# A change to a kernel

A Trainium2 kernel in raw Bass. Each change is traced through the code before it is run; then its result is given, and at the end why.

## The inputs

From the reference program:

~~~python
D_MODEL = 1024
BATCH = 1
SEQ = 512
DEPTH = 1
EPS = 1e-6
CHUNK = 128
SSD_INNER = D_MODEL
SSD_HEADDIM = 64
SSD_HEADS = SSD_INNER // SSD_HEADDIM
SSD_GROUPS = 2
SSD_STATE = 128
SSD_CONV = 4
SSD_CONV_DIM = SSD_INNER + 2 * SSD_GROUPS * SSD_STATE
LRU_WIDTH = D_MODEL
LRU_BLOCKS = 4
LRU_BLOCK = LRU_WIDTH // LRU_BLOCKS
LRU_CONV = 4
LRU_C = 8.0
RET_HEADS = 4
RET_QK_DIM = D_MODEL // (2 * RET_HEADS)
RET_V_DIM = D_MODEL // RET_HEADS
RET_WIDTH = RET_HEADS * RET_V_DIM
ROPE_BASE = 10000.0
FFN_DIM = 3 * D_MODEL
FFN_CONV = 3
N_BRANCHES = 3
IN_SPLITS = (SSD_INNER, SSD_CONV_DIM, SSD_HEADS, LRU_WIDTH, LRU_WIDTH,
             RET_HEADS * RET_QK_DIM, RET_HEADS * RET_QK_DIM, RET_WIDTH, RET_WIDTH,
             N_BRANCHES * D_MODEL)
IN_PROJ_DIM = sum(IN_SPLITS)
DEPTH_2 = 2
N_A_LAYERS = DEPTH_2 // 2
N_B_LAYERS = DEPTH_2 - N_A_LAYERS
D_FF = 2816
FFN_HALF = 0.5
MEM_TOKENS = 256
MEM_HEADS = 4
MEM_HEAD_DIM = 64
MEM_WIDTH = MEM_HEADS * MEM_HEAD_DIM
def setup_inputs(seed=0):
    out = dict(first_inputs(seed))
    for name, value in second_inputs(seed + 1).items():
        if name != "x":
            out[name + "_2"] = value
    return out
def setup_inputs(seed=0):
    import zlib
    import numpy as np
    out = dict(_drawn_inputs(seed))
    spreads = {}
    factors = {'ssd_conv_b': 2.708,
     'ssd_norm': 3.94,
     'lru_b_a': 8.0,
     'lru_b_i': 8.0,
     'norm_ffn': 2.726,
     'ffn_conv_b': 3.8,
     'mem_norm_g_2': 8.0,
     'g_mem_q_2': 8.0,
     'g_mem_k_2': 8.0,
     'g_q_lora_2': 8.0,
     'g_q_nope_2': 8.0,
     'g_q_rope_2': 8.0,
     'kv_norm_g_2': 8.0,
     'g_ckv_2': 8.0,
     'g_k_nope_2': 8.0,
     'g_k_rope_2': 8.0}
    for name, (base, spread) in spreads.items():
        noise = np.random.default_rng([zlib.crc32(name.encode()), seed]).standard_normal(out[name].shape)
        drawn = base * np.exp(spread * noise) if base else spread * noise
        out[name] = __import__('jax').numpy.asarray(drawn.astype(out[name].dtype))
    for name, factor in factors.items():
        out[name] = (out[name] * factor).astype(out[name].dtype)
    return out
~~~

## The kernel

This version passes the check below. Parts that the changes do not touch are left out, as marked.

~~~python
from contextlib import ExitStack
import numpy as np
import concourse.bass as bass
from concourse import mybir
F32 = mybir.dt.float32
F32R = mybir.dt.float32r
I32 = mybir.dt.int32
ALU = mybir.AluOpType
ACT = mybir.ActivationFunctionType
AX = mybir.AxisListType
P = 128
S = 512
D = 1024
DT = D // P
CH = S // P
EPS = 1e-6
KB = 8
RAW, HL = 4, 4
# ... lines 19 to 22 left out
KH = KB // 2
# ... lines 24 to 95 left out
def at(c, i, step):
    return c if i is None else i * step + c
# ... lines 98 to 122 left out
    def columns(self, k, side, which, e=None):
# ... lines 124 to 141 left out
        self.reg, self.per, self.bodies, self.base = reg, per, bodies, self.n
# ... lines 143 to 145 left out
def build(nc, A, out):
    with ExitStack() as ctx:
        def sb(stack, name, shape, dt=F32):
            return stack.enter_context(nc.sbuf_tensor(name, shape, dt))
        def sem(name):
            return ctx.enter_context(nc.semaphore(name))
# ... lines 152 to 163 left out
        tmp = sb(ctx, "tmp", [P, 4, S])
        cpad = sb(ctx, "cpad", [P, 2, S + 4])
        acc = sb(ctx, "acc", [P, S])
        rstd = sb(ctx, "rstd", [P, S])
# ... lines 168 to 172 left out
        with ExitStack() as one:
# ... lines 174 to 193 left out
            r1 = one.enter_context(ExitStack())
# ... lines 195 to 300 left out
        mem_vt1 = rstd[:].rearrange("p (a n) -> p a n", n=MEM)
        cq_hi, cq_lo = h_hi[:, 0:3], h_lo[:, 0:3]
        left, right = slice(0, H), slice(H, S)
        RAW_OF = {"b11": 0, "b21": 1, "t1": 2, "t3": 3, "c": 4, "t2": 5, "t4": 6}
        HIGH_OF = {"b11": 0, "b21": 1, "t1": 2, "t2": 3, "c": 4, "t3": 5, "t4": 6}
        class HalfProducts:
            def __init__(self, nth, before, after, x_of, raw, low, raw_b, low_b, room, rounds, gated, gated_hi, gated_lo):
                self.base, self.index, self.before, self.after = UNITS * nth, nth, before, after
                self.x_of, self.raw, self.low, self.raw_b, self.low_b = x_of, raw, low, raw_b, low_b
# ... lines 310 to 315 stand in the diff
                return self.raw[p][RAW_OF[kind]]
            def unit_low(self, kind, p):
                return self.low[p][RAW_OF[kind]]
            def unit_high(self, kind):
                place = 2 * (self.before.n + 4) + HIGH_OF[kind]
                return w_hi[:, place // 2 % HL, S * (place % 2):S * (place % 2) + S]
            def high_b(self):
                return w_hi[:, (self.before.n + 4) % HL].rearrange("p (a n) -> p a n", n=S)
            def unit_bank(self, p, which):
                t = self.before.t + KH
# ... lines 326 to 329 left out
        thirds = lambda *bufs: [r[:].rearrange("p k n -> p (k n)")[:, S * j:S * j + S] for r in bufs for j in range(3 * KH // 2)]
        def places(hi, lo, rsv_hi, rsv_lo):
            return {"a11": (hi, lo, 0, 0), "s3": (hi, lo, 0, H), "a12": (hi, lo, KH, 0), "a22": (hi, lo, KH, H),
                    "r1": (rsv_hi, rsv_lo, 0, 0), "s2": (rsv_hi, rsv_lo, 0, H), "v4": (rsv_hi, rsv_lo, 0, 2 * H)}
# ... lines 334 to 375 left out
        dve_step = sem("dve_step")
# ... lines 377 to 425 left out
        t1_loaded = [sem(f"t1_loaded{p}") for p in range(2)]
# ... lines 427 to 431 left out
        b_high = sem("b_high")
# ... lines 433 to 437 left out
        b_low = sem("b_low")
        c_low = sem("c_low")
        t1_low = sem("t1_low")
# ... lines 441 to 446 left out
        p5_done = sem("p5_done")
# ... lines 448 to 451 left out
        c21_taken = sem("c21_taken")
# ... lines 453 to 457 left out
        gate_scaled = sem("gate_scaled")
# ... lines 459 to 462 left out
        z_made = sem("z_made")
        z_squared = sem("z_squared")
        sums_made = sem("sums_made")
# ... lines 466 to 485 left out
        STEPS = [(mem_pairs, 0), (mem_pairs, 1), (mla_pairs, 0), (mem_pairs, 2), (mla_pairs, 1), (mem_pairs, 3)]
# ... lines 487 to 543 left out
        block = ctx.enter_context(nc.Block())
        @block.sync
        def _(sp):
            wst = A["wstream"]
            sp.dma_start(vec[:, 0:DT], A["vec"][:, 0:DT]).then_inc(gain_loaded, 16)
            sp.dma_start(raw[:, 0], wst[0]).then_inc(w_loaded[0], 16)
            for j in range(DT // 2):
                sp.dma_start(x[:, 2 * j:2 * j + 2], A["x"][:, 2 * j:2 * j + 2]).then_inc(x_loaded[j], 16)
            sp.dma_start(raw[:, 1], wst[1]).then_inc(w_loaded[1], 16)
            sp.dma_start(mats[:, 0:2], A["mats"][:, 0:2]).then_inc(ones_loaded, 16)
            sp.dma_start(mats[:, 2:], A["mats"][:, 2:]).then_inc(const_loaded, 16)
            sp.dma_start(vec[:, DT:], A["vec"][:, DT:]).then_inc(const_loaded, 16)
            for n in range(2, RAW):
                sp.dma_start(raw[:, n], wst[n]).then_inc(w_loaded[n], 16)
            def load(n, i=None):
                sp.wait_ge(panel_done, at(n + 1, i, RAW))
                src = wst[n + RAW] if i is None else wst[bass.ds(i * RAW + (n + RAW), 1)].rearrange("a p n -> (a p) n")
                sp.dma_start(raw[:, n % RAW], src).then_inc(w_loaded[n % RAW], 16)
            def loads(first, last):
                rounds = (last - first) // RAW
                if rounds > 1:
                    with sp.Fori(0, rounds) as i:
                        for n in range(first, first + RAW):
                            load(n, i)
                    first += rounds * RAW
                for n in range(first, last):
                    load(n)
            def unit_load(f, u, i=None):
                p = u % 2
# ... lines 573 to 583 stand in the diff
                if later:
                    sp.wait_ge(p7_done, f.nth(u - 1, i))
                sp.dma_start(f.unit_raw("t3", p), src[:, 2 * S:3 * S]).then_inc(t3_loaded[p], 16)
            loads(0, ST["mem0"].n + 4)
            unit_load(third, 0)
# ... lines 589 to 591 left out
            with sp.Fori(0, (UNITS - 2) // 2) as i:
# ... lines 593 to 595 left out
            sp.wait_ge(mla_pairs.scored, mla_pairs.count(mla_pairs.steps - 1, 1))
# ... lines 597 to 599 left out
            with sp.Fori(0, (UNITS - 2) // 2) as i:
# ... lines 601 to 603 left out
            for t in range(DT):
                sp.wait_ge(posted, ST["s1b_out"].s + t + 1)
                sp.dma_start(out[:, t], x[:, t]).then_inc(out_stored, 16)
            sp.wait_ge(out_stored, 16 * DT)
        @block.gpsimd
        def _(pool):
            def split_run(run):
                first, last = POOL_RUNS[run]
                def one(n, i=None):
                    pool.wait_ge(hi_ready, at(n + 1, i, RAW))
                    nc.gpsimd.tensor_tensor(lows(n), raw[:, n % RAW], w_hi[:, n % HL].bitcast(F32), ALU.subtract)\
                        .then_inc(lo_by_pool, 1)
                def beside(n):
# ... lines 617 to 620 left out
                    nc.gpsimd.tensor_tensor(by_tile(w_hi[:, n % HL]), by_tile(raw[:, n % RAW]),
                                            by_tile(w_hi[:, n % HL]).bitcast(F32), ALU.subtract).then_inc(lo_by_pool, 1)
# ... lines 623 to 652 left out
            def unit_sums(f, u, i=None):
                p = u % 2
                src = A["pairs"][f.base + u] if i is None else A["pairs"][bass.ds(i * 2 + (f.base + u), 1)].rearrange("a p n -> (a p) n")
                pool.wait_ge(t1_loaded[p], f.landed(u, i))
                pool.dma_start(f.unit_raw("t1", p), src[:, 2 * S:3 * S], accum_op=ALU.add).then_inc(t1_summed[p], 16)
                pool.wait_ge(t3_loaded[p], f.landed(u, i))
                pool.dma_start(f.unit_raw("t3", p), src[:, 3 * S:4 * S], accum_op=ALU.add).then_inc(t3_summed[p], 16)
# ... lines 660 to 678 left out
        def _(pe):
# ... lines 680 to 690 left out
            def bank_free(t, i=None, step=0):
                if t >= BANKS:
                    pe.wait_ge(drained, at(t - BANKS + 1, i, step))
            def tile_part(n, t, hi, lo, part, parts, ktiles, i=None, nstep=0, tstep=0, ready=None, cols=S, more=None,
                          between=None, order=None):
                if n == 0:
                    pe.wait_ge(head_lo, 1)
                else:
                    pe.wait_ge(lo_of(n), at(split_count(n), i, nstep))
# ... lines 700 to 715 left out
            def small_tile(n, t, hi, lo, ready=None):
                pe.wait_ge(lo_of(n), split_count(n))
                bank_free(t)
                for k in range(KB):
                    if ready:
                        pe.wait_ge(ready[0], ready[1](k))
                    both = w_hi[:, n % HL, k * P:(k + 1) * P]
# ... lines 723 to 725 left out
            def gemm(name, hi, lo, ready=None, ktiles=KB, groups=None, in_second=None, more=None,
                     between=None, order=None, during=None):
                st, parts = ST[name], -(-ktiles // KB)
                def body(i, o):
                    first = i is not None or o == 0
                    for b in range(4):
                        for part in range(parts):
# ... lines 733 to 735 left out
                            tile_part(st.n + (4 * o + b) * parts + part, st.t + 4 * o + b, hi, lo, part, parts, ktiles,
                                      i, 4 * parts, 4, ready if start else None, more=more if start else None,
                                      between=between if start else (KB // 2, in_second) if in_second and i is None and o == 0 and b == 1
# ... lines 739 to 838 left out
            for j in range(DT):
                tile_part(st.n + j, st.t + j, u_hi, u_lo, 0, 1, KB, ready=(u_ready, lambda k: k + 1) if j == 0 else None,
                          between=(4, first_sum) if j == 2 else None)
# ... lines 842 to 1087 left out
            def middle(j):
                if j == 5:
                    first_values(1)
                if j < 6:
                    first_scores(j - 2)
                if 3 <= j < 7:
                    first_turned(j - 3, 0)
                if j == 7:
                    first_values(3)
            for j in range(2, 9):
                conv_part(ST["conv"], j, middle=(lambda: middle(j)) if j < 8 else None)
# ... lines 1099 to 1102 left out
            def seven_products(f, out):
                def half_products(kind, x, u, which, first, ks=range(KH)):
                    hi, lo, tile, col0 = f.x_of[x]
                    dst, cols = f.unit_bank(u % 2, which), slice(col0, col0 + H)
                    for k in ks:
                        sl = slice(P * k, P * k + P)
                        w1, w0 = f.unit_high(kind)[:, sl], f.unit_low(kind, u % 2)[:, sl]
                        x1, x0 = hi[:, tile + k, cols], lo[:, tile + k, cols]
                        start = first and k == 0
                        nc.tensor.matmul(dst, w1, x1, start=start, stop=False, skip_group_check=not first)
                        nc.tensor.matmul(dst, w1, x0, start=False, stop=False, skip_group_check=not first)
                        mm = nc.tensor.matmul(dst, w0, x1, start=False, stop=k == KH - 1, skip_group_check=not first)
                    return mm
                Z1, Z2, Z3 = range(3)
                def fourth(u, i=None):
                    pe.wait_ge(t4_low, f.nth(u + 1, i))
                    pe.wait_ge(c22_taken, f.nth(u + 1, i))
                    half_products("t4", "a22", u, Z1, False).then_inc(p4_done, 1)
                def from_sixth(u, i=None, middle=None):
# ... lines 1122 to 1152 stand in the diff
                    pe.wait_ge(drained, t + KH + 2)
                    half_products("b21", "a12", 0, Z3, True, most)
                    pe.wait_ge(t1_low, f.nth(1))
                    pe.wait_ge(drained, t + KH + 3)
                    half_products("t1", "r1", 0, Z2, True, most)
                    pe.wait_ge(x_low, x0 + 4 * KH - 3)
                    half_products("b11", "a11", 0, Z1, True, (KH - 1,)).then_inc(p1_done, 1)
                    pe.wait_ge(x_low, x0 + 4 * KH - 2)
                    half_products("b21", "a12", 0, Z3, True, (KH - 1,)).then_inc(p2_done, 1)
                    pe.wait_ge(x_low, x0 + 4 * KH - 1)
                    half_products("t1", "r1", 0, Z2, True, (KH - 1,)).then_inc(p5_done, 1)
                    pe.wait_ge(x_low, x0 + 4 * KH)
                    from_sixth(0, middle=late_sum)
                first_unit()
                unit(1)
                with pe.Fori(0, f.rounds) as i:
                    for u in (2, 3):
                        unit(u, i)
                for u in range(2 + 2 * f.rounds, UNITS):
                    unit(u)
                pe.wait_ge(c21_taken, f.nth(UNITS - 1))
                gemm(out, f.gated_hi, f.gated_lo, (mid_split, lambda k: f.base + k + 1), F2, between=(KH, lambda: fourth(UNITS - 1)))
# ... lines 1175 to 1331 left out
            gemm("wo1", h_hi, h_lo, (mla_pairs.pv_taken, lambda k: min(k + 1, MLA_HEADS)),
                 more=(mem_pairs.pv_taken, lambda k: mem_pairs.t0 + k - MLA_HEADS + 1 if k >= MLA_HEADS else 0),
                 between=(2, lambda: pair_values(len(STEPS) - 1)), order=(0, 1, 2, 3, 6, 7, 4, 5), groups=(0, 1))
            seven_products(last, "s1b_out")
        @block.scalar
        def _(act):
            norms, aux = [0], [0]
            def high(n, i=None, step=0):
# ... lines 1340 to 1342 left out
                act.wait_ge(w_loaded[r], at(16 * (n // RAW + 1), i, 4 * step))
                if n >= HL:
                    act.wait_ge(panel_done, at(n - HL + 1, i, step))
# ... lines 1346 to 1348 left out
            def drain(n, t, dst, i=None, step=0, tstep=0, func=ACT.Copy, rows=slice(0, P), cols=S, bias=0.0, scale=1.0, src=None):
                act.wait_ge(panel_done, at(n + 1, i, step))
                src = bank(t) if src is None else src
                nc.scalar.activation(dst, src[rows, 0:cols], func, bias=bias, scale=scale).then_inc(drained, 1)
            def stage_slot(s, i=None, step=0):
                if s >= 2:
                    act.wait_ge(posted, at(s - 1, i, step))
                return stage[:, s % 2]
# ... lines 1357 to 1585 left out
            for j in range(DT):
# ... lines 1587 to 1591 left out
                drain(st.n + j, st.t + j, rope_in[j % 4])
            st = ST["ret"]
            def g_drain(j):
                k = st.n + g_panel(j)
                split(k + 1)
                drain(k, st.t + g_tile(j), sgl[:, j], func=ACT.Silu)
            def gate2_drain(c):
                k = st.n + gate2_panel(c)
                split(k + 1)
                drain(k, st.t + gate2_tile(c), qk[:, c // 2 + 4 * (c % 2)], func=ACT.Sigmoid)
# ... lines 1602 to 1643 left out
            gates("f1_in", ACT.Gelu_apprx_tanh,
                  lambda c, i: act.wait_ge(conv_done, at(CV["f1_in"] + c + 1, i, 2)), lambda: root_and_split("f1_in"))
            gemm("f1_out", to_stage("f1_out"), parts=3)
            def silus(name, first=None):
                gates(name, ACT.Silu, lambda c, i: act.wait_ge(drained, at(ST[name].t + 2 * c + 1, i, 4)), first)
# ... lines 1649 to 1685 left out
            def seven_products(f, out):
                def half_high(kind, high, u, i=None):
                    nc.scalar.activation(f.unit_high(kind), f.unit_raw(kind, u % 2), ACT.Copy).then_inc(high, 1)
                def high_b(u, i=None):
                    act.wait_ge(b_loaded[u % 2], f.landed(u, i))
                    if u:
                        act.wait_ge(p2_done, f.nth(u, i))
                    nc.scalar.activation(f.high_b(), f.raw_b[u % 2], ACT.Copy).then_inc(b_high, 1)
                def high_t1(u, i=None):
                    act.wait_ge(t1_summed[u % 2], f.landed(u, i))
                    if u:
                        act.wait_ge(p5_done, f.nth(u, i))
                    half_high("t1", t1_high, u)
                def high_t2(u, i=None):
                    act.wait_ge(t2_made, f.nth(u + 1, i))
                    if u:
                        act.wait_ge(p6_done, f.nth(u, i))
                    half_high("t2", t2_high, u)
                def high_c(u, i=None):
                    act.wait_ge(c_loaded[u % 2], f.landed(u, i))
                    if u:
                        act.wait_ge(p3_done, f.nth(u, i))
                    half_high("c", c_high, u)
# ... lines 1709 to 1713 left out
                def high_t4(u, i=None):
                    act.wait_ge(t4_made, f.nth(u + 1, i))
                    if u:
                        act.wait_ge(p4_done, f.nth(u, i))
                    half_high("t4", t4_high, u)
                def unit_gate(u, i=None):
                    if u:
                        act.wait_ge(c21_taken, f.nth(u + 1, i))
                    else:
                        act.wait_ge(gate_scaled, f.index + 1)
                    nc.scalar.activation(tmp[:, u % 2], tmp[:, u % 2], ACT.Silu).then_inc(gate_done, 1)
                def halved(q):
                    k = q // 2
                    if q % 2 == 0:
                        act.wait_ge(sums_made, 3 * (KH * f.index + k) + 1)
                        nc.scalar.activation(x_hi[:, k], z_room(q), ACT.Copy).then_inc(x_high, 1)
                        return
                    act.wait_ge(sums_made, 3 * (KH * f.index + k) + 2)
                    nc.scalar.activation(s_hi[:, k, 0:S], tmp[:, 2], ACT.Copy).then_inc(x_high, 1)
# ... lines 1733 to 1742 stand in the diff
                def squared(q):
                    nc.scalar.activation(cpad[:, q % 2, 4:], x[:, PAIRED[q]], ACT.Square).then_inc(z_squared, 1)
                def first_copied(u, i=None):
                    p = u % 2
                    act.wait_ge(p1_done, f.nth(u + 1, i))
                    if u >= 2:
                        act.wait_ge(mid_made, f.nth(u - 1, i))
                    elif u:
                        act.wait_ge(x_low, 4 * KH * (f.index + 1) - 2)
                    nc.scalar.activation(tmp[:, p, left], f.unit_bank(p, 0), ACT.Copy).then_inc(p1_copied, 1)
                def fifth_copied(u, i=None):
# ... lines 1754 to 1800 stand in the diff
                        unit(u, i)
                for u in range(2 + 2 * f.rounds, UNITS - 1):
                    unit(u)
                def gated_high(first, last):
                    for k in range(first, last):
# ... lines 1806 to 1819 stand in the diff
                gated_high(7, 9)
                act.wait_ge(p7_done, f.nth(UNITS))
                def last_gates(c, part):
                    if c == part == 0:
                        gated_high(9, 18)
                        act.wait_ge(p4_done, f.nth(UNITS))
                        unit_gate(u)
# ... lines 1827 to 1835 left out
            def latent_roots(c, part):
                if (c, part) == (1, 2):
                    latent_root(rstd[:], 2 * P)
# ... lines 1839 to 1880 left out
            def uq_drain(g, first=0):
                for k in range(2 * g + first, min(2 * g + 2, 9)):
                    drain(st.n + UQ_PANEL[g], st.t + UQ_TILE[k], q_rope[:, k - 2] if 2 <= k < 5 else q_nope[:, k if k < 2 else k - 3])
            def mem1_drain(j):
                drain(st.n + MEM1_PANEL[j], st.t + MEM1_TILE[j], mem_k1[:, j], cols=MEM)
# ... lines 1886 to 1914 left out
            drain(st.n + UQ_PANEL[2], st.t + UQ_TILE[4], q_rope[:, 2])
# ... lines 1916 to 1944 left out
        def _(dve):
# ... lines 1946 to 1951 left out
            def split(n, i=None, step=0):
                if n >= PANELS or split_by_pool(n):
                    return
                dve.wait_ge(hi_ready, at(n + 1, i, step))
# ... lines 1956 to 1964 left out
            def drained_tile(t, i=None, step=0):
                dve.wait_ge(drained, at(t + 1, i, step))
# ... lines 1967 to 2014 left out
            def scaled(n, t, dst, i=None, step=0, scale=rstd[:]):
                dve.wait_ge(panel_done, at(n + 1, i, step))
# ... lines 2017 to 2158 left out
            def lru_taps(c):
# ... lines 2160 to 2162 left out
                for back in range(1, 4):
                    later = dst[:, back:]
# ... lines 2165 to 2420 left out
            def two_halves(name, first_half, mid, first=None, scale=rstd[:], behind=None):
                st = ST[name]
                early = EARLY.get(name, 0)
                def body(i, o):
                    for pr in range(2):
# ... lines 2426 to 2441 left out
                        dve.wait_ge(act_done, at(GATES[name] + c + 1, i, 2))
# ... lines 2443 to 2466 left out
            def two_roots():
                both = spare[:, 1]
# ... lines 2469 to 2501 left out
            def memory_lo(l, mem, hi, lo, tiles):
                for k in tiles:
                    dve.wait_ge(mem_cast, 8 * l + k + 1)
                    v.scalar_tensor_tensor(out=lo[:, k], in0=mem[:, k], scalar=vcol("mem_norm_g_2", 8 * l + k),
                                           in1=hi[:, k].bitcast(F32), op0=ALU.mult, op1=ALU.subtract).then_inc(h_ready, 1)
# ... lines 2507 to 2576 left out
                conv_part(st, 3 + j // 3, j % 3, 3)
            attended(mem_first, 1, FIRST_OUT)
            clear_acc()
            def seven_products(f):
                def half_low(kind, high, low, u, i=None):
# ... lines 2582 to 2592 stand in the diff
                def low_t2(u, i=None):
                    dve.wait_ge(t4_made, f.nth(u + 1, i))
                    half_low("t2", t2_high, t2_low, u, i)
                def low_t3(u, i=None):
                    half_low("t3", t3_high, t3_low, u, i)
                def low_t4(u, i=None):
                    half_low("t4", t4_high, t4_low, u, i)
                def low_c(u, i=None):
                    dve.wait_ge(t2_made, f.nth(u + 1, i))
                    half_low("c", c_high, c_low, u, i)
                def sum_t2(u, i=None):
                    p = u % 2
                    dve.wait_ge(t1_summed[p], f.landed(u, i))
                    dve.wait_ge(c_loaded[p], f.landed(u, i))
                    v.tensor_tensor(f.unit_raw("t2", p), f.unit_raw("t1", p), f.unit_raw("c", p), ALU.add).then_inc(t2_made, 1)
                def sum_t4(u, i=None):
                    p = u % 2
                    dve.wait_ge(b_loaded[p], f.landed(u, i))
                    dve.wait_ge(t2_made, f.nth(u + 1, i))
                    v.tensor_tensor(f.unit_raw("t4", p), f.unit_raw("t2", p), f.unit_raw("b21", p), ALU.add).then_inc(t4_made, 1)
                st, (x_hi, x_lo), (s_hi, s_lo), x0 = f.before, f.x_of["a11"][:2], f.x_of["r1"][:2], 4 * KH * f.index
                def halved_sums(q):
                    k = q // 2
                    dve.wait_ge(z_made, DT * f.index + q + 1)
                    if q % 2 == 0:
                        z = z_room(q)
                        v.tensor_tensor(z[:, right], z[:, left], z[:, right], ALU.subtract).then_inc(sums_made, 1)
                        return
                    z = z_room(q - 1)
                    done(v.scalar_tensor_tensor(out=tmp[:, 2, right], in0=z[:, right], scalar=-1.0, in1=tmp[:, 1, right],
                                                op0=ALU.mult, op1=ALU.subtract))
                    v.tensor_tensor(tmp[:, 2, left], tmp[:, 2, right], z[:, left], ALU.add).then_inc(sums_made, 1)
                    v.tensor_tensor(tmp[:, 3, left], tmp[:, 2, right], tmp[:, 1, left], ALU.add).then_inc(sums_made, 1)
                def halved_lows(q):
                    k = q // 2
                    if q % 2 == 0:
                        dve.wait_ge(x_high, x0 + 4 * k + 1)
                        v.tensor_tensor(x_lo[:, k], z_room(q), x_hi[:, k].bitcast(F32), ALU.subtract).then_inc(x_low, 1)
                        return
                    dve.wait_ge(x_high, x0 + 4 * k + 2)
                    v.tensor_tensor(x_lo[:, KH + k], tmp[:, 1], x_hi[:, KH + k].bitcast(F32), ALU.subtract).then_inc(x_low, 1)
                    dve.wait_ge(x_high, x0 + 4 * k + 3)
                    v.tensor_tensor(s_lo[:, k, 0:S], tmp[:, 2], s_hi[:, k, 0:S].bitcast(F32), ALU.subtract).then_inc(x_low, 1)
                    dve.wait_ge(x_high, x0 + 4 * k + 4)
                    v.tensor_tensor(s_lo[:, k, S:S + H], tmp[:, 3, left], s_hi[:, k, S:S + H].bitcast(F32), ALU.subtract)\
                        .then_inc(x_low, 1)
                def squares_added(q):
                    dve.wait_ge(z_squared, DT * f.index + q + 1)
                    done(v.tensor_tensor(acc[:], acc[:], cpad[:, q % 2, 4:], ALU.add)) if q < DT - 1 else \
# ... lines 2642 to 2669 stand in the diff
                    dve.wait_ge(p1_copied, f.nth(u + 1, i))
                    dve.wait_ge(p2_done, f.nth(u + 1, i))
                    v.tensor_tensor(tmp[:, p, left], tmp[:, p, left], f.unit_bank(p, 2), ALU.add).then_inc(c11_taken, 1)
                def between_right(u, i=None):
                    p = u % 2
                    dve.wait_ge(p5_copied, f.nth(u + 1, i))
                    dve.wait_ge(p6_done, f.nth(u + 1, i))
                    v.tensor_tensor(stage[:, p, left], stage[:, p, right], f.unit_bank(p, 0), ALU.subtract).then_inc(e_taken, 1)
                def second_right(u, i=None):
                    p = u % 2
                    dve.wait_ge(p7_done, f.nth(u + 1, i))
                    v.tensor_tensor(stage[:, p, right], stage[:, p, right], f.unit_bank(p, 0), ALU.subtract).then_inc(c22_taken, 1)
                def first_right(u, i=None):
                    p = u % 2
                    dve.wait_ge(e_taken, f.nth(u + 1, i))
                    dve.wait_ge(p3_done, f.nth(u + 1, i))
                    v.tensor_tensor(stage[:, p, left], stage[:, p, left], f.unit_bank(p, 2), ALU.add).then_inc(c12_taken, 1)
                def left_scaled(u, i=None):
                    p = u % 2
                    dve.wait_ge(c11_taken, f.nth(u + 1, i))
                    v.tensor_tensor(tmp[:, p, left], tmp[:, p, left], rstd[:, left], ALU.mult)
                def second_left(u, i=None):
                    p = u % 2
                    dve.wait_ge(p4_done, f.nth(u + 1, i))
                    v.tensor_tensor(tmp[:, p, right], f.unit_bank(p, 0), rstd[:, right], ALU.mult).then_inc(c21_taken, 1)
                def unit_mid(u, i=None):
                    p = u % 2
                    dve.wait_ge(gate_done, f.nth(u + 1, i))
# ... lines 2698 to 2751 stand in the diff
                def gated_low(first, last):
                    for k in range(first, last):
                        dve.wait_ge(mid_high, f.nth(k + 1))
# ... lines 2755 to 2771 stand in the diff
                def last_units(c, part):
                    if c == part == 0:
                        gated_low(7, 14)
                        second_left(UNITS - 1)
                        gated_low(14, 18)
                        unit_mid(UNITS - 1)
                        gated_low(18, UNITS)
# ... lines 2779 to 2788 left out
            def rotary_turns(quarter):
                done(v.tensor_scalar(turns, angle, 1.0 / (2 * np.pi), quarter, ALU.mult, ALU.add))
                done(v.tensor_scalar(turns, turns, magic, magic, ALU.add, ALU.subtract))
# ... lines 2792 to 2820 left out
            n, t, top, low = ST["ckv"].n + 2, ST["ckv"].t + 2, slice(0, 64), slice(64, P)
            dve.wait_ge(panel_done, n + 1)
            v.tensor_tensor(tmp[top, 2], bank(t)[low], rstd[low], ALU.mult)
            v.tensor_tensor(krope[top, 0], bank(t)[top], rstd[top], ALU.mult).then_inc(drained, 1)
# ... lines 2825 to 3028 left out
    I = {k: np.asarray(a) for k, a in inputs.items()}
# ... lines 3030 to 3033 left out
        I[name] = np.concatenate([I[name].reshape(-1), np.zeros(P - SSD_HEADS, np.float32)])
    for name in ("g_mem_q_2", "g_mem_k_2", "g_q_rope_2", "g_k_rope_2"):
        I[name] = np.repeat(I[name].reshape(-1, 1, 64), 2, 1)
# ... lines 3037 to 3050 left out
~~~

## The check

Each version is built for the chip and then run in the instruction-level simulator with its race detector on. The run must end, and the outputs must be finite and agree with the reference within bounds. A version can fail by a data race, a semaphore race, a deadlock, NaN or inf, wrong values, a read of memory that it has not written, or a refusal by the build. The simulator fills memory that was never written with NaN and refuses most reads of bytes that still belong to an earlier tile.

## Change 1, to the kernel above

~~~diff
--- before.py
+++ after.py
@@ -310,6 +310,8 @@
                 self.room, self.rounds, self.gated, self.gated_hi, self.gated_lo = room, rounds, gated, gated_hi, gated_lo
             def nth(self, u, i=None):
                 return at(self.base + u, i, 2)
+            def nth_block(self, u, block, i=None):
+                return at(2 * (self.base + u) + block, i, 4)
             def landed(self, u, i=None):
                 return at(16 * (self.base // 2 + u // 2 + 1), i, 16)
             def unit_raw(self, kind, p):
@@ -573,11 +575,11 @@
                 src = A["pairs"][f.base + u] if i is None else A["pairs"][bass.ds(i * 2 + (f.base + u), 1)].rearrange("a p n -> (a p) n")
                 later = i is not None
                 if later:
+                    sp.wait_ge(p5_done, f.nth(u - 1, i))
+                sp.dma_start(f.unit_raw("t1", p), src[:, 0:S]).then_inc(t1_loaded[p], 16)
+                if later:
                     sp.wait_ge(p2_done, f.nth(u - 1, i))
                 sp.dma_start(f.raw_b[p], src[:, 0:2 * S].rearrange("p (a n) -> p a n", n=S)).then_inc(b_loaded[p], 16)
-                if later:
-                    sp.wait_ge(p5_done, f.nth(u - 1, i))
-                sp.dma_start(f.unit_raw("t1", p), src[:, 0:S]).then_inc(t1_loaded[p], 16)
                 if later:
                     sp.wait_ge(p3_done, f.nth(u - 1, i))
                 sp.dma_start(f.unit_raw("c", p), src[:, 3 * S:4 * S]).then_inc(c_loaded[p], 16)
@@ -1122,31 +1124,32 @@
                     pe.wait_ge(t2_low, f.nth(u + 1, i))
                     pe.wait_ge(p1_copied, f.nth(u + 1, i))
                     half_products("t2", "s2", u, Z1, False).then_inc(p6_done, 1)
-                    if middle:
-                        middle()
                     pe.wait_ge(c_low, f.nth(u + 1, i))
                     pe.wait_ge(c11_taken, f.nth(u + 1, i))
                     half_products("c", "v4", u, Z3, True).then_inc(p3_done, 1)
+                    if middle:
+                        middle()
                     pe.wait_ge(t3_low, f.nth(u + 1, i))
                     pe.wait_ge(e_taken, f.nth(u + 1, i))
                     half_products("t3", "s3", u, Z1, False).then_inc(p7_done, 1)
                 def unit(u, i=None):
-                    pe.wait_ge(b_low, f.nth(u + 1, i))
+                    pe.wait_ge(b_low, f.nth_block(u, 1, i))
                     if u >= 2:
                         pe.wait_ge(c21_taken, f.nth(u - 1, i))
                     else:
                         pe.wait_ge(drained, f.before.t + DT)
                     half_products("b11", "a11", u, Z1, True).then_inc(p1_done, 1)
+                    pe.wait_ge(t1_low, f.nth(u + 1, i))
+                    half_products("t1", "r1", u, Z2, True).then_inc(p5_done, 1)
+                    fourth(u - 1, i)
+                    pe.wait_ge(b_low, f.nth_block(u, 2, i))
                     if u >= 2:
                         pe.wait_ge(c12_taken, f.nth(u - 1, i))
                     half_products("b21", "a12", u, Z3, True).then_inc(p2_done, 1)
-                    fourth(u - 1, i)
-                    pe.wait_ge(t1_low, f.nth(u + 1, i))
-                    half_products("t1", "r1", u, Z2, True).then_inc(p5_done, 1)
                     from_sixth(u, i)
                 def first_unit():
                     t, most, x0 = f.before.t, range(KH - 1), 4 * KH * f.index
-                    pe.wait_ge(b_low, f.nth(1))
+                    pe.wait_ge(b_low, f.nth_block(0, 2))
                     pe.wait_ge(drained, t + KH + 1)
                     pe.wait_ge(x_low, x0 + 4 * KH - 4)
                     half_products("b11", "a11", 0, Z1, True, most)
@@ -1733,10 +1736,12 @@
                     act.wait_ge(sums_made, 3 * (KH * f.index + k) + 3)
                     nc.scalar.activation(s_hi[:, k, S:S + H], tmp[:, 3, left], ACT.Copy).then_inc(x_high, 1)
                 st, x_hi, s_hi = f.before, f.x_of["a11"][0], f.x_of["r1"][0]
-                def gained(q):
+                def gained(q, between=None):
                     c = PAIRED[q]
                     act.wait_ge(posted, st.s + q + 1)
                     nc.scalar.activation(z_room(q), x[:, c], ACT.Copy, scale=vcol("norm_g_2", 8 * (3 * f.index + 2) + c)).then_inc(z_made, 1)
+                    if between:
+                        between()
                     if q % 2:
                         act.wait_ge(z_made, DT * f.index + q + 1)
                         nc.scalar.activation(x_hi[:, c], z_room(q), ACT.Copy).then_inc(x_high, 1)
@@ -1754,47 +1759,51 @@
                     p = u % 2
                     act.wait_ge(p5_done, f.nth(u + 1, i))
                     nc.scalar.activation(stage[:, p, right], f.unit_bank(p, 1), ACT.Copy).then_inc(p5_copied, 1)
-                for q in range(DT):
+                for q in range(DT - 1):
                     drain(st.n + q, st.t + q, stage_slot(st.s + q))
                     if q < DT - 2:
                         split(st.n + q + 1)
-                    elif q == DT - 2:
+                    else:
                         high_b(0)
                     if q % 2:
                         halved(q - 1)
                     gained(q)
-                    if q < DT - 1:
-                        squared(q)
+                    squared(q)
                     if q and q % 2 == 0:
                         halved(q - 1)
-                    if q == DT - 2:
-                        high_t1(0)
-                        high_t2(0)
-                halved(DT - 1)
+                high_t1(0)
+                high_t2(0)
+                q = DT - 1
+                drain(st.n + q, st.t + q, stage_slot(st.s + q))
+                gained(q, lambda: halved(q - 1))
+                halved(q)
                 first_copied(0)
                 high_c(0)
-                squared(DT - 1)
+                squared(q)
                 high_t3(0)
                 fifth_copied(0)
                 high_b(1)
+                high_t1(1)
                 high_t4(0)
-                high_t1(1)
                 high_t2(1)
+                high_c(1)
                 root()
-                high_c(1)
                 def unit(u, i=None):
+                    first_copied(u, i)
+                    fifth_copied(u, i)
                     high_t3(u, i)
-                    first_copied(u, i)
-                    high_b(u + 1, i)
                     if u == 1:
                         act.wait_ge(p4_done, f.nth(1))
                         nc.scalar.activation(tmp[:, 0, right], f.unit_bank(0, 0), ACT.Copy).then_inc(c21_taken, 1)
                     high_t4(u, i)
-                    unit_gate(u - 1, i)
-                    fifth_copied(u, i)
+                    if u > 1:
+                        unit_gate(u - 1, i)
+                    high_b(u + 1, i)
                     high_t1(u + 1, i)
                     high_t2(u + 1, i)
                     high_c(u + 1, i)
+                    if u == 1:
+                        unit_gate(0)
                 unit(1)
                 with act.Fori(0, f.rounds) as i:
                     for u in (2, 3):
@@ -1806,14 +1815,14 @@
                         act.wait_ge(mid_made, f.nth(k + 1))
                         nc.scalar.activation(f.gated_hi[:, k], f.gated_tile(k), ACT.Copy).then_inc(mid_high, 1)
                 u, st = UNITS - 1, f.after
+                first_copied(u)
+                fifth_copied(u)
                 high_t3(u)
-                first_copied(u)
                 gated_high(0, 3)
+                high_t4(u)
+                unit_gate(u - 1)
                 act.wait_ge(p2_done, f.nth(UNITS))
                 high(st.n)
-                high_t4(u)
-                unit_gate(u - 1)
-                fifth_copied(u)
                 gated_high(3, 7)
                 act.wait_ge(p6_done, f.nth(UNITS))
                 high(st.n + 1)
@@ -2582,11 +2591,14 @@
                     dve.wait_ge(high, f.nth(u + 1, i))
                     v.tensor_tensor(f.unit_low(kind, u % 2), f.unit_raw(kind, u % 2), f.unit_high(kind).bitcast(F32), ALU.subtract)\
                         .then_inc(low, 1)
-                def low_b(u, i=None):
-                    both, low = f.raw_b[u % 2], f.low_b[u % 2]
+                def low_b11(u, i=None):
+                    dve.wait_ge(b_high, f.nth(u + 1, i))
+                    v.tensor_tensor(f.unit_low("b11", u % 2), f.unit_raw("b11", u % 2), f.unit_high("b11").bitcast(F32), ALU.subtract)\
+                        .then_inc(b_low, 1)
+                def low_b21(u, i=None):
                     dve.wait_ge(t4_made, f.nth(u + 1, i))
-                    dve.wait_ge(b_high, f.nth(u + 1, i))
-                    v.tensor_tensor(low, both, f.high_b().bitcast(F32), ALU.subtract).then_inc(b_low, 1)
+                    v.tensor_tensor(f.unit_low("b21", u % 2), f.unit_raw("b21", u % 2), f.unit_high("b21").bitcast(F32), ALU.subtract)\
+                        .then_inc(b_low, 1)
                 def low_t1(u, i=None):
                     dve.wait_ge(t2_made, f.nth(u + 1, i))
                     half_low("t1", t1_high, t1_low, u, i)
@@ -2642,28 +2654,30 @@
                         v.tensor_tensor(acc[:], acc[:], cpad[:, q % 2, 4:], ALU.add).then_inc(tile_squared, DT)
                 split(st.n + 1)
                 for q in range(DT):
-                    if q == DT - 1:
-                        halved_sums(q - 1)
-                        low_t2(0)
                     drained_tile(st.t + q)
                     xt = x[:, PAIRED[q]]
                     v.tensor_tensor(xt, xt, stage[:, (st.s + q) % 2], ALU.add).then_inc(posted, 1)
-                    if 0 < q < DT - 1:
+                    if q:
                         halved_sums(q - 1)
                     if q < DT - 2:
                         split(st.n + q + 2)
                     elif q == DT - 2:
-                        low_b(0)
+                        low_b11(0)
+                        low_b21(0)
                     if q in (1, 3):
                         sum_t2(q // 2)
-                    if q:
+                    if 0 < q < DT - 2:
                         squares_added(q - 1)
+                    if 0 < q < DT - 1:
                         halved_lows(q - 1)
                     if q in (1, 3):
                         sum_t4(q // 2)
                     if q == DT - 2:
+                        squares_added(q - 1)
                         low_t1(0)
+                low_t2(0)
                 halved_sums(DT - 1)
+                halved_lows(DT - 2)
                 halved_lows(DT - 1)
                 def first_left(u, i=None):
                     p = u % 2
@@ -2698,54 +2712,60 @@
                     dve.wait_ge(c12_taken, f.nth(u + 1, i))
                     tile = f.gated_tile(u, i)
                     v.tensor_tensor(tile, tmp[:, p], stage[:, p], ALU.mult).then_inc(mid_made, 1)
+                def unit(u, i=None):
+                    second_right(u - 1, i)
+                    if u == 2 and i is None:
+                        low_t4(1)
+                        dve.wait_ge(c21_taken, f.nth(1))
+                        v.tensor_tensor(tmp[:, 0], tmp[:, 0], rstd[:], ALU.mult).then_inc(gate_scaled, 1)
+                        low_b21(2)
+                    first_right(u - 1, i)
+                    low_t2(u, i)
+                    if u == 2 and i is None:
+                        unit_mid(0)
+                    low_c(u, i)
+                    second_left(u - 1, i)
+                    sum_t2(u + 1, i)
+                    low_t3(u, i)
+                    first_left(u, i)
+                    left_scaled(u, i)
+                    sum_t4(u + 1, i)
+                    between_right(u, i)
+                    unit_mid(u - 1, i)
+                    low_b11(u + 1, i)
+                    low_t1(u + 1, i)
+                    low_b21(u + 1, i)
+                    low_t4(u, i)
                 first_left(0)
                 low_c(0)
+                squares_added(DT - 2)
                 squares_added(DT - 1)
                 low_t3(0)
                 between_right(0)
-                low_b(1)
+                low_b11(1)
+                low_t1(1)
                 low_t4(0)
-                low_t1(1)
                 second_right(0)
+                low_b21(1)
+                first_right(0)
                 low_t2(1)
                 low_c(1)
-                low_t3(1)
                 dve.wait_ge(rms_done, norms[0] + 1)
                 norms[0] += 1
                 done(v.reciprocal(rstd[:, left], rstd[:, left]))
+                sum_t2(2)
+                low_t3(1)
                 first_left(1)
-                first_right(0)
                 left_scaled(1)
+                sum_t4(2)
+                between_right(1)
+                low_b11(2)
+                low_t1(2)
                 done(v.reciprocal(rstd[:, right], rstd[:, right]))
-                dve.wait_ge(c21_taken, f.nth(1))
-                v.tensor_tensor(tmp[:, 0], tmp[:, 0], rstd[:], ALU.mult).then_inc(gate_scaled, 1)
-                low_t4(1)
-                between_right(1)
-                sum_t2(2)
-                sum_t4(2)
-                unit_mid(0)
-                low_b(2)
-                low_t1(2)
-                low_t2(2)
-                low_c(2)
-                def unit(u, i=None):
-                    second_right(u - 1, i)
-                    low_t3(u, i)
-                    first_left(u, i)
-                    first_right(u - 1, i)
-                    left_scaled(u, i)
-                    second_left(u - 1, i)
-                    sum_t2(u + 1, i)
-                    sum_t4(u + 1, i)
-                    unit_mid(u - 1, i)
-                    low_t4(u, i)
-                    between_right(u, i)
-                    low_b(u + 1, i)
-                    low_t1(u + 1, i)
-                    low_t2(u + 1, i)
-                    low_c(u + 1, i)
-                with dve.Fori(0, f.rounds) as i:
-                    for u in (2, 3):
+                unit(2)
+                unit(3)
+                with dve.Fori(0, f.rounds - 1) as i:
+                    for u in (4, 5):
                         unit(u, i)
                 for u in range(2 + 2 * f.rounds, UNITS - 1):
                     unit(u)
@@ -2755,17 +2775,19 @@
                         v.tensor_tensor(f.gated_lo[:, k], f.gated_tile(k), f.gated_hi[:, k].bitcast(F32), ALU.subtract).then_inc(mid_split, 1)
                 u, st = UNITS - 1, f.after
                 second_right(u - 1)
+                first_right(u - 1)
+                low_t2(u)
+                low_c(u)
+                gated_low(0, 1)
+                second_left(u - 1)
                 low_t3(u)
-                gated_low(0, 1)
+                gated_low(1, 3)
                 first_left(u)
-                first_right(u - 1)
                 left_scaled(u)
-                second_left(u - 1)
-                gated_low(1, 3)
+                between_right(u)
                 unit_mid(u - 1)
                 split(st.n)
                 low_t4(u)
-                between_right(u)
                 gated_low(3, 7)
                 second_right(u)
                 first_right(u)
~~~

### Trace

**Step 1. The hunks in order.**
- `nth_block(u, block, i)` is a count of two increments per unit, used on `b_low`.
- `unit_load`: the `t1` load (wait `p5_done`) moves before the `b` load (wait `p2_done`).
- PE: `middle()` moves after p3. `unit` becomes b11, t1, fourth(u-1), b21, sixth onward. Waits on `b_low` are split.
- ACT head: `gained` gets `between`. The last q is peeled, with `halved(6)` inside `gained(7)`.
- ACT `unit` is reordered, with `unit_gate(0)` at the end of unit 1. The ACT tail is reordered.
- DVE: `low_b` is split into `low_b11` and `low_b21`. The head moves `low_t2(0)`, `halved_lows(6)`, `squares_added(5)` and `squares_added(6)`.
- DVE `unit` is reordered, units 2 and 3 are unrolled, and the loop has `rounds - 1` trips over (4, 5). The DVE tail is reordered.

**Step 2. `b_low` counts.** `nth_block(u, block, i)` gives 4i + 2(base+u) + block. DVE emits b11(0), b21(0), b11(1), b21(1), then b11(2) in the prologue, b21(2) inside unit(2), and b11(3), b21(3) at its end. So b11(2) brings 2·base+5, which is what PE `unit(2)` block 1 asks, and b21(2) brings +6. In the loop at u=4, i=0, DVE produces unit 5's pair at +11 and +12, and PE asks the same. Only DVE increments it. `low_b21` has no `b_high` wait of its own, but `low_b11(u)` waited on DVE earlier. The counts agree.

**Step 3. Raw reloads.** Could the earlier `t1` load overwrite bytes still read? On ACT and DVE the readers of raw t1 are `sum_t2`, `high_t1` and `low_t1`. `low_t1` waits `t2_made` and `t1_high`, PE waits `t1_low`, and the load waits `p5_done` of unit u-2: all closed. Raw b readers are `sum_t4`, `high_b` and both lows; `low_b21` waits `t4_made`, and p2 waits block 2. That closes the b load too. With `i` None neither load has a wait between, so the order is immaterial.

**Step 4. PSUM Z2.** t1(u) now starts before the `c12_taken` wait. Is Z2 of unit u-2 drained? The remaining wait is `c21_taken` nth(u-1), that is `second_left(u-2)`. DVE runs it after `between_right(u-2)`, which waited `p5_copied`, the ACT read of Z2. For u=2 the increment is ACT's copy in unit 1, after `fifth_copied(0)` on the same strict FIFO. For u=1, `drained` at `before.t + DT` covers it. Closed, and no PE write meets a reader.

**Step 5. Z1 and Z3.** t2 waits `p1_copied`, t3 waits `e_taken`, t4 waits `c22_taken`, and the next same-parity b11 waits `c21_taken`. b21 keeps `c12_taken` and c keeps `c11_taken`. `unit_bank` is left out; b11(u) already preceded fourth(u-1) in the passing version, and only t1(u) newly does. Banks of the two parities must already differ for Z1, and Z2(1) was written without a wait on Z1(0)'s later readers. No new pair shows in printed lines.

**Step 6. `late_sum`.** Its body and bank are omitted. It now follows c(0). `squared(7)` on ACT follows `high_c(0)`; DVE's `squares_added(6)` and `(7)` follow `low_c(0)`. PE c(0) needs only `low_c(0)` and `first_left(0)`, both earlier, so no cycle forms. `root()` after `high_c(1)` needs p3(0), which precedes `late_sum`. Fine.

**Step 7. Head, x_high order.** In `gained(7)`, z is made, `halved(6)` increments to 4k+1, the x_hi copy to 4k+2, and `halved(7)` to +3 and +4. `halved_lows(6)` and `(7)` wait exactly these. `halved(6)` waits `halved_sums(6)`, which DVE now runs after `posted` of q=7, while `gained(7)` waits that `posted`. There is no loop. `gained(7)` writes tmp[:, 1] (the odd z as `halved_sums` reads it); the last reader, `halved_lows(5)`, is on DVE at q=6, before the posted increment. `squared(7)` overwrites cpad[1], read by `squares_added(5)` at q=6, also before it.
`first_copied(0)` writes tmp[0]; p1(0) waits x_low 4KH-3, so `halved_lows(6)` is done. `first_copied(1)` waits 4KH-2, past the tmp[:, 1] read.

**Step 8. High slots.** Does peeling let a high overwrite a live panel? b takes the slot of n+4, t1 and t2 that of n+5; both follow `drain` of q=6, which waits panel_done n+7. c, t3 and t4 follow drain of q=7. The rolling highs wait p2, p5, p6, p3, p7 and p4 of the previous unit, and every low read precedes the PE product. Nothing is overtaken.

**Step 9. Deadlock, prologue.** ACT unit(1) reaches `high_b(2)` after p4(0) and p2(1). p4(0) needs `low_t4(0)` and `second_right(0)`, and p2(1) needs `low_b21(1)`; all stand on DVE before `low_b11(2)`. DVE's `rms_done` wait follows `low_c(1)`, and ACT's `root` follows `high_c(1)`. p6(1) needs `low_t2(1)` and p3(1) needs `low_c(1)` with `first_left(1)`, so ACT passes `high_t2(2)` and `high_c(2)`.
`unit_gate(0)` waits `gate_scaled`, made in DVE unit(2) after `second_right(1)`, `low_t4(1)` and ACT's c21; p7(1) needs `between_right(1)`, already past. `unit_mid(0)` follows `gate_scaled` and `low_t2(2)`, whose high was made before. Then `first_copied(2)` gets mid_made. p2(2) needs `low_b21(2)`, ahead of DVE's `first_left(2)`. It runs.

**Step 10. Middle trip, u=4.** PE: b11(4), t1(4) lowered in DVE unit 3; fourth(3) needs `low_t4(3)` (end of unit 3) and `second_right(3)` (start of unit 4). ACT: `first_copied(4)` needs mid 2, made in DVE unit 3; `fifth_copied(4)` then overwrites stage[0], freed by that same mid. `high_t4(4)` needs p4(3); `unit_gate(3)` needs `second_left(3)`, behind `low_t2(4)` and `low_c(4)`, whose highs came in ACT unit 3. `high_b(5)` needs p2(4); DVE reaches `low_b11(5)` after `between_right(4)` and `unit_mid(3)`, with `gate_done` given first. Low buffers: `low_t4(4)` overwrites t4(2), read by p4(2), waited in `second_left(2)`; the others lie behind p7(3). No cycle.

**Step 11. Index ranges.** Unrolling 2, 3 and looping `rounds - 1` times from 4 ends at the same unit; the static rest begins at 2 + 2·rounds. The u==2 block runs once per product. `gated_tile` is left out, but stays called with affine indices.

**Step 12. c21_taken by two engines.** ACT adds the first; DVE waits `nth(1)` in unit(2) before `second_left(1)`. Ordered.

**Step 13. Tail.** `gated_low(0, 1)` before `second_left(20)` (taking 22 units, from F2's use) needs `gated_high(0, 3)`, which needs p1, p5 of the last unit and earlier mids, not `second_left`. `high_t4` and `unit_gate` of the tail need p4 and c21 of the unit before, both reachable; `split(st.n)` needs `high(st.n)` after p2 of the last unit, which asks nothing of later DVE work. `second_left` precedes PE's final c21 wait.

**Step 14. Weighing.** No printed line gives a race, cycle or wrong operand. The riskiest new access is t1(u) into Z2 ahead of `c12_taken`; it is closed by `pe.wait_ge(c21_taken, f.nth(u - 1, i))` together with `between_right`'s `p5_copied` wait. The unseen parts include `late_sum`, `z_room`, `unit_bank` and `gated_tile`. The forecast is a pass.

Verdict before the run: it passes the check (chance of passing: 85 in 100).

### Result

The version failed with a data race.

~~~text
RaceCondition: Single-core race (core 0)
READ(rstd) without proper synchronization with prior op WRITE(rstd) which is DVE instruction #1437, but this READ is only synchronized with DVE instructions through #1436.
Prior Instruction I-17818 : DVE TensorTensor wait:S[z_made]>=7 out=[dt.float32@rstd_set+256:[[512, 128], [1, 256]]] in=[dt.float32@rstd_set:[[512, 128], [1, 256]], dt.float32@rstd_set+256:[[512, 128], [1, 256]]] op=AluOpType.subtract  update:S[sums_made]++1
Current Instruction I-17823 : DVE TensorScalarPtr wait:S[z_made]>=8 out=[dt.float32@tmp_set+1280:[[2048, 128], [1, 256]]] in=[dt.float32@rstd_set+256:[[512, 128], [1, 256]], -1, dt.float32@tmp_set+768:[[2048, 128], [1, 256]]] op0=AluOpType.mult reverse0=False op1=AluOpType.subtract reverse1=False apply_transpose=False is_tensor_scalar_addr=False is_scalar_tensor_tensor=True is_tensor_tensor_scan=False negate_second_output=False  update:S[dve_step]++1
~~~

## Trying a fix

The message names DVE's write of `z[:, right]` in `halved_sums(6)` (wait `z_made` 7) as #1437, and its read in `halved_sums(7)` (wait `z_made` 8), ordered only through #1436. `z` lies in the `rstd` set. Same-engine order does not make the written half readable. The odd branch had only the `z_made` wait, which used to suffice: ACT ran `halved(q - 1)`, waiting for `sums_made`, before `gained(q)`. The changed `gained(q, lambda: halved(q - 1))` increments `z_made` to 8 first and waits for `sums_made` 10 afterwards, so that indirect order is gone. A repair must order the write before the read. A DVE wait for `sums_made` at `3 * (KH * f.index + k) + 1` does that directly, keeps the new ACT order and covers both products. The other odd q of this helper still have the ACT order.

~~~diff
--- before.py
+++ after.py
@@ -2632,4 +2632,5 @@
                         return
                     z = z_room(q - 1)
+                    dve.wait_ge(sums_made, 3 * (KH * f.index + k) + 1)
                     done(v.scalar_tensor_tensor(out=tmp[:, 2, right], in0=z[:, right], scalar=-1.0, in1=tmp[:, 1, right],
                                                 op0=ALU.mult, op1=ALU.subtract))
~~~

The write in `halved_sums(q - 1)` brings `sums_made` to exactly the awaited count, since each pair adds three, and it stands earlier on DVE. The wait therefore orders the read and cannot block. No count or memory changes. The remaining risk is a second fault that this one hid: the reordered units, the bank of `late_sum` and `gated_tile` rest on left-out lines, while the printed waits around them look closed. Chance of passing: 77 in 100.

The patched version passed the check.

The run confirms that this read was the fault reported, and the check found no second one behind it; the patched version was not run on a chip. The wait cures the fault and gives up no part of the change. At q of 1, 3 and 5 it adds nothing, because ACT's `halved(q - 1)` already precedes `gained(q)`. The forecast's doubts about `late_sum` and `gated_tile` rested on left-out lines.

## Why change 1 failed

The rule is the message's: queue order does not synchronise a DVE read with a DVE write. The Trainium skill's VectorE page likewise says the pipeline flush does not make such a read safe. Before the change a second path also gave the order: `halved_lows(6)` stood between writer and reader and waited on `x_high`. The change moved it behind the reader.

On a chip harm is unlikely: `low_t2(0)` stands between, and the page measured that one intervening DVE op removes the stale read. That is a measurement, not a guarantee, and no run here shows it.

The trace in hindsight. Step 7 missed the fault. It wrote "In `gained(7)`, z is made, `halved(6)` increments to 4k+1", stating the new order, and then asked whether the `x_high` counts matched, whether a loop formed and whether `tmp` or `cpad` was overwritten too early. It did not ask what orders the write of `z[:, right]` before its read in the next call. No step listed all the reads of `halved_sums` with the wait covering each.

The printed code was enough to find it: the only wait ahead of the read in the odd branch of `halved_sums` was the one on `z_made`, and the diff moves the steps that had carried the order.

Step 14's "No printed line gives a race" falls with it. Its chosen riskiest access, `t1` into Z2, is not the pair reported, and the patched version passed with that access unchanged.

To carry over. When a change moves an increment ahead of another wait on the same engine, or moves a waiting step past a consumer, recheck which semaphore still proves each same-engine VectorE write finished before its read, since queue order alone does not.
